# A change to a kernel

A Trainium2 kernel in raw Bass. Each change is traced through the code before it is run; then its result is given, and at the end why.

## The inputs

From the reference program:

~~~python
D_MODEL = 1024
BATCH = 1
SEQ = 512
DEPTH = 2
N_MIXERS = 2
ALPHA = (2 * DEPTH) ** 0.25
BETA = (8 * DEPTH) ** -0.25
LN_EPS = 1e-5
N_A = (DEPTH + 1) // 2
N_B = DEPTH // 2
D_FF = 2816
ML_HEADS = 4
ML_DQK = D_MODEL // (2 * ML_HEADS)
ML_DV = D_MODEL // ML_HEADS
ML_QK = ML_HEADS * ML_DQK
ML_PROJ = 2 * ML_QK + 2 * D_MODEL + 4 * ML_HEADS
CHUNK = 64
HEAD_DIM = 64
N_Q_HEADS = D_MODEL // HEAD_DIM
N_KV_HEADS = 4
GROUP = N_Q_HEADS // N_KV_HEADS
WINDOW = 128
BLOCK = 128
AT_PROJ = (N_Q_HEADS + 2 * N_KV_HEADS) * HEAD_DIM
MASK_VALUE = -1e30
HG_HEADS = 4
HG_DIM = 128
HG_WIDTH = HG_HEADS * HG_DIM
HG_CHUNK = 64
NSA_HEADS = 8
NSA_KV_HEADS = 2
NSA_GROUP = NSA_HEADS // NSA_KV_HEADS
NSA_DIM = 64
NSA_WIDTH = NSA_HEADS * NSA_DIM
NSA_KV_WIDTH = NSA_KV_HEADS * NSA_DIM
CMP_LEN = 32
CMP_STRIDE = 16
CMP_HIDDEN = 256
SLC_LEN = 64
SLC_TOP = 16
SLC_QBLOCK = 32
WINDOW_2 = 512
SWA_QBLOCK = 128
N_BRANCH = 3
MIX_WIDTH = HG_WIDTH + NSA_WIDTH
ROPE_THETA = 10000.0
def setup_inputs(seed=0):
    out = dict(first_inputs(seed))
    for name, value in second_inputs(seed + 1).items():
        if name != "x":
            out[name + "_2"] = value
    return out
def setup_inputs(seed=0):
    import zlib
    import numpy as np
    out = dict(_drawn_inputs(seed))
    spreads = {}
    factors = {'ml_norm_g': 8.0,
     'at_sink': 8.0,
     'hg_lb_logits_2': 8.0,
     'q_gain_2': 7.082,
     'k_gain_2': 7.718,
     'cmp_pe_k_2': 7.852}
    for name, (base, spread) in spreads.items():
        noise = np.random.default_rng([zlib.crc32(name.encode()), seed]).standard_normal(out[name].shape)
        drawn = base * np.exp(spread * noise) if base else spread * noise
        out[name] = __import__('jax').numpy.asarray(drawn.astype(out[name].dtype))
    for name, factor in factors.items():
        out[name] = (out[name] * factor).astype(out[name].dtype)
    return out
~~~

## The kernel

This version passes the check below. Parts that the changes do not touch are left out, as marked.

~~~python
from contextlib import ExitStack
import numpy as np
import concourse.bass as bass
from concourse import mybir
P = 128
T = 512
D = 1024
KD = D // P
FF = 2816
KF = FF // P
ALPHA = 4 ** 0.25
LN_EPS = 1e-5
# ... lines 13 to 29 left out
V_SINK = 112
V_LB = 128
V_HGN = 144
V_QG, V_KG = 146, 148
# ... lines 34 to 38 left out
    one = np.ones((P, P), np.float32)
# ... lines 40 to 57 left out
    seen = np.zeros((P, 4, 32), bool)
# ... lines 59 to 74 left out
def table_spans():
    at, spans = 0, {}
# ... lines 77 to 82 left out
class Queue:
    def __init__(self, sem):
        self.sem = sem
        self.n = 0
        self.items = []
        self.seen = {}
    def wait(self, waits):
        for w in waits:
            if w is None:
                continue
            if isinstance(w, (list, tuple)) and not (len(w) == 2 and isinstance(w[0], str)):
                self.wait(w)
                continue
            sem, value = w
            if self.seen.get(sem, 0) < value:
                self.seen[sem] = value
                self.items.append(("wait", sem, value))
    def put(self, fn, waits, signal=True):
        self.wait(waits)
# ... lines 102 to 105 left out
        self.items.append(("do", fn, self.sem))
        return (self.sem, self.n)
    def play(self, eng, sems):
        for kind, a, b in self.items:
            if kind == "wait":
# ... lines 111 to 115 left out
class Vec(Queue):
    def tt(self, out, a, b, op, *w):
        return self.put(lambda e: e.tensor_tensor(out, a, b, op), w)
    def ts(self, out, a, s1, op0, *w, s2=None, op1=None):
        if op1 is None:
            return self.put(lambda e: e.tensor_scalar(out, a, s1, None, op0), w)
        return self.put(lambda e: e.tensor_scalar(out, a, s1, s2, op0, op1), w)
    def stt(self, out, a, s, b, op0, op1, *w):
        return self.put(lambda e: e.scalar_tensor_tensor(out=out, in0=a, scalar=s, in1=b, op0=op0, op1=op1), w)
    def copy(self, out, a, *w):
        return self.put(lambda e: e.tensor_copy(out, a), w)
# ... lines 127 to 134 left out
    def fill(self, out, v, *w):
        return self.put(lambda e: e.memset(out, v), w)
class Act(Queue):
# ... lines 138 to 141 left out
    def copy(self, out, a, *w):
        return self.put(lambda e: e.activation(out, a, ACT.Copy), w)
class Pe(Queue):
    def mm(self, out, l, r, start, stop, *w, signal=False):
        return self.put(lambda e: e.matmul(out, l, r, start=start, stop=stop), w, signal)
    def turn(self, out, a, ident, *w, signal=False):
        return self.put(lambda e: e.transpose(out, a, ident), w, signal)
class Buf:
    def __init__(self, ap):
        self.ap = ap
        self.free = []
# ... lines 153 to 167 left out
def build(nc, xin, wst, vec, tab, mats_in, out, plan):
    with ExitStack() as ctx:
        def sem(name):
            return ctx.enter_context(nc.semaphore(name))
        def sb(name, shape, dt=F32, scope=ctx):
            return scope.enter_context(nc.sbuf_tensor(name, shape, dt))
        sems = {k: sem("s_" + k) for k in ("pe", "dve", "act", "pool", "out")}
        for i in range(NLD):
            sems[f"ld{i}"] = sem(f"s_ld{i}")
        for i in range(NRAW):
            sems[f"raw{i}"] = sem(f"s_raw{i}")
# ... lines 179 to 197 left out
        def load(dst, src, *w):
            i, n = loads[0] % NLD, loads[0] // NLD
            loads[0] += 1
            sp.wait([w, (f"ld{i}", 16 * n) if n else None])
# ... lines 202 to 209 left out
        def prep(u):
# ... lines 211 to 213 left out
            sp.wait([rawfree.get(u - NRAW)])
# ... lines 215 to 236 left out
        def gemm(kt, hi, lo, out, waits, *w, first=True, last=True, n=None):
            tok = None
            for k in range(kt):
# ... lines 240 to 248 left out
                pe.mm(out, wh, hi(k), a, False, need, waits(k), *(w if k == 0 else ()))
# ... lines 250 to 276 left out
        def spawn(g, now=False):
            if now:
                next(g, None)
            pending.append(g)
# ... lines 281 to 316 left out
        dve.wait([c0])
        act.wait([c0])
        pe.wait([c0])
# ... lines 320 to 322 left out
        class Norm:
# ... lines 324 to 327 left out
            def add(self, k, t):
# ... lines 329 to 341 left out
        def layer_norm(nm, l, scale_next):
# ... lines 343 to 348 left out
            for k in range(KD):
# ... lines 350 to 353 left out
                t = pe.mm(b2.ap, mean1024, s.ap, k == 0, k == KD - 1, a, b2.free if k == 0 else None, signal=True)
# ... lines 355 to 361 left out
            for k in range(KD):
# ... lines 363 to 365 left out
                y = dve.ts(xr[:, k, :], xr[:, k, :], g, ALU.mult, a, n, s2=o, op1=ALU.add)
# ... lines 367 to 372 left out
        def rms_norm(nm, col):
            b = next_bank()
            m = pe.mm(b.ap, mean1024, nm.acc.ap, True, True, nm.tok, b.free, signal=True)
# ... lines 376 to 381 left out
            for k in range(KD):
                g = vc[:, col + k:col + k + 1]
# ... lines 384 to 390 left out
        def residual(k, b, t, by, nm):
            d = dve.stt(xr[:, k, :], b.ap, by, xr[:, k, :], ALU.mult, ALU.add, t, st["xr"][k])
            b.free = [d]
            st["xr"][k] = d
            if nm is not None:
                nm.add(k, d)
        mem_free = []
        def ffn(by, nm):
# ... lines 399 to 402 left out
            free = list(mem_free)
            hready = []
            for j in range(KF):
# ... lines 406 to 411 left out
                a = act.copy(hh[:, j, :], h.ap, d, free)
# ... lines 413 to 421 left out
        def out_proj(nm):
            bs = [next_bank(), next_bank()]
            for f, t in enumerate(pair(*bs)):
                residual(f, bs[f], t, 1.0, nm)
# ... lines 426 to 429 left out
        def to_tokens(dst, src, b, *w):
            for i in range(4):
                t = pe.turn(b.ap[:, i * P:(i + 1) * P], src[:, i * P:(i + 1) * P], ident, *(list(w) + b.free if i == 0 else []), signal=(i == 3))
            c = dve.copy(dst, b.ap.rearrange("p (i f) -> p i f", i=4), t)
# ... lines 434 to 437 left out
        def fence(last=None):
            if last is None:
                last = [(q.sem, q.n) for q in (pe, act, dve, pool) if q.n]
            for q in (pe, act, dve, pool, sp):
                q.wait(list(last))
        def col(c, n=1, rows=slice(0, P)):
            return vc[rows, c:c + n]
        def over(ap, n):
# ... lines 446 to 451 stand in the diff
            st["x"][k] = [a, d]
            return d
        def mlstm():
            fence(mem_free)
            scope = ExitStack()
            def bufs(name, n, shape):
                return [Buf(sb(f"m{name}{i}", shape, F32, scope)) for i in range(n)]
# ... lines 459 to 462 left out
            le, ge, one, mean256 = (tb[:, i * P:(i + 1) * P] for i in range(4))
            ct = table(tb[:, :], "mle", "mean256")
            rows = [sb(f"mr{i}", [64, T], F32, scope) for i in range(3)]
            nM, nm, fx = (r[:, :] for r in rows)
            at = sb("mat", [P, 4 * 64], F32, scope)
            nb, nkb, eb = bufs("n", 2, [P, T]), bufs("nk", 2, [P, T]), bufs("e", 2, [P, T])
            wt, pt = bufs("w", 2, [P, T]), bufs("p", 2, [P, T])
# ... lines 470 to 472 left out
            def gates(b, t):
# ... lines 474 to 477 left out
                a = act.act(g, b.ap, ACT.Identity, t, [x.free for x in four], bias=col(V_GB))
                b.free = [a]
                d = dve.copy(f[0:64, :], g[64:128, :], a)
# ... lines 481 to 483 left out
                d = dve.ts(e2[0:64, :], e2[0:64, :], 1.0, ALU.add, a)
                a = act.act(e1[0:64, :], e2[0:64, :], ACT.Ln, d)
                d = dve.stt(f[0:64, :], f[0:64, :], 0.0, e1[0:64, :], ALU.min, ALU.subtract, a)
                d1 = dve.fill(e2[0:64, :], 1.0)
                yield
                dve.scan(e1[0:32, :], e2[0:32, :], f[0:32, :], ALU.mult, ALU.add, d, d1)
                d = dve.scan(e1[32:64, ::-1], e2[32:64, :], f[32:64, ::-1], ALU.mult, ALU.add)
# ... lines 491 to 493 left out
                d = dve.ts(nM, f[0:64, :], -1.0, ALU.mult, d, s2=1.0, op1=ALU.mult)
# ... lines 495 to 501 left out
                for i in range(4):
                    t = pe.turn(b.ap[:, i * 64:(i + 1) * 64], fx[:, i * P:(i + 1) * P], ident[0:64, 0:64], r, b.free, signal=True)
                done["at"] = act.copy(at[:, :], b.ap[:, 0:256], t)
                b.free = [done["at"]]
                banks.append(b)
                done["rows"] = r
                spawn(bound(0, 0))
            def bound(h, r):
                n = 2 * h + r
                one_row = ident[0:64, 32 * r + h:32 * r + h + 1].broadcast_to([64, P])
                m, nk, e = nb[n % 2], nkb[n % 2], eb[n % 2]
                b = yield from take(banks)
                t = pe.mm(b.ap, one_row, nM, True, True, b.free, done["rows"], signal=True)
                a = act.copy(m.ap[:, :], b.ap, t, m.free)
                yield
                t = pe.mm(b.ap, one_row, nm, True, True, a, signal=True)
# ... lines 518 to 521 left out
                d = dve.tt(blocks(nk.ap[:, :]), blocks(m.ap[:, :]), over(ge if r == 0 else le, 4), ALU.add, a, nk.free, ct)
                done["b", n] = (a, a2, d)
            def mix(h):
                need = [("q", h), ("k", h), ("v", h, 0), ("v", h, 1), "at"]
# ... lines 526 to 528 left out
                for r in range(2):
# ... lines 530 to 532 left out
                    if n < 7:
                        spawn(bound((n + 1) // 2, (n + 1) % 2))
                    a, a2, d = done["b", n]
                    m, e, nk = nb[n % 2], eb[n % 2], nkb[n % 2]
                    acc = None
                    for i, s in enumerate(range(4) if r == 0 else range(3, -1, -1)):
                        lo, hi = (s * P, T) if r == 0 else (0, (s + 1) * P)
                        b = yield from take(banks)
                        w, p = wt[i % 2], pt[i % 2]
                        t = pe.mm(b.ap[:, lo:hi], k.ap[:, s * P:(s + 1) * P], q.ap[:, lo:hi], True, True, b.free, done["q", h], done["k", h], signal=True)
                        bias = at[:, s * 64 + 32 * r + h:s * 64 + 32 * r + h + 1]
                        x = act.act(w.ap[:, s * P:(s + 1) * P], nk.ap[:, s * P:(s + 1) * P], ACT.Exp, d, done["at"], w.free, bias=bias)
# ... lines 545 to 563 left out
                    spawn(finish(h, r, acc, e, a2, t))
                    yield
            def finish(h, r, acc, e, a2, t):
                s1 = yield from take(temps)
                x = act.act(s1.ap, acc[2].ap, ACT.Abs, t, s1.free)
                acc[2].free = [x]
                banks.append(acc[2])
                y = dve.tt(s1.ap, s1.ap, e.ap[:, :], ALU.max, x, a2)
                e.free = [y]
                y = dve.recip(s1.ap, s1.ap, y)
                for c in range(2):
                    o = hs[:, 2 * h + c, :]
                    if r == 0:
                        y2 = dve.tt(o, acc[c].ap, s1.ap, ALU.mult, y)
                        done["h", 2 * h + c] = y2
                        acc[c].free = [y2]
                    else:
                        s = yield from take(temps)
                        y2 = dve.tt(s.ap, acc[c].ap, s1.ap, ALU.mult, y, s.free)
                        acc[c].free = [y2]
                        g = pool.tt(o, o, s.ap, ALU.add, y2, done["h", 2 * h + c])
# ... lines 585 to 587 left out
                s1.free = [y2]
                temps.append(s1)
# ... lines 590 to 597 left out
                pe.mm(b.ap, mean256, hs[:, 2 * h, :], True, False, w, b.free)
                t = pe.mm(b.ap, mean256, hs[:, 2 * h + 1, :], False, True, signal=True)
# ... lines 600 to 607 left out
                for c in range(2):
                    t = pe.mm(b.ap, mean256, ss[c].ap, c == 0, c == 1, a, b.free, signal=True)
                s, s2 = ss
                s2.free = [t]
                temps.append(s2)
                a = act.act(s.ap, b.ap, ACT.Sqrt, t, bias=col(V_EPS))
# ... lines 614 to 616 left out
                for c in range(2):
                    i = 2 * h + c
                    done["n", i] = dve.stt(hs[:, i, :], hs[:, i, :], col(V_MNG + i), s.ap, ALU.mult, ALU.mult, r)
                s.free = [done["n", i]]
                temps.append(s)
            def copied(b, t, dst, scale, key):
                done[key] = act.act(dst.ap[:, :], b.ap, ACT.Copy, t, dst.free, scale=scale)
                b.free = [done[key]]
            for h in range(4):
                bs = [next_bank(2), next_bank(2)]
                if h == 0:
                    tg, t = pair(*bs)
                    spawn(gates(bs[0], tg), now=True)
                    copied(bs[1], t, qb[0], 1.0, ("q", 0))
                    b = next_bank(2)
                    copied(b, project(b), kb[0], P ** -0.5, ("k", 0))
                else:
                    copied(bs[0], project(bs[0]), qb[h % 2], 1.0, ("q", h))
                    copied(bs[1], project(bs[1]), kb[h % 2], P ** -0.5, ("k", h))
                for c in range(2):
# ... lines 637 to 639 left out
                    spawn(transposed(v, v.ap[:, :, c * P:(c + 1) * P], b, t, banks, temps, done, ("v", h, c)), now=True)
# ... lines 641 to 643 left out
                spawn(mix(h))
# ... lines 645 to 657 left out
                    done["m", c] = dve.tt(hs[:, c, :], hs[:, c, :], og[:, c, :], ALU.mult, done["n", c], done["o", c])
                d = store_parts(c, hs[:, c, :], done["m", c], st["xused"])
            st["ticks"] = (3,)
            scope.close()
            mem_free[:] = [d, st["x"][7]]
        def window():
# ... lines 664 to 683 stand in the diff
                s = tmp[c % 2]
                a = act.copy(s.ap, b.ap, t, s.free)
                b.free = [a]
                t, d = to_tokens(vt[:, :, c * P:(c + 1) * P], s.ap, bank[4 + c % 2], a)
                s.free = [t]
            for c in range(8):
                b = next_bank()
# ... lines 691 to 697 stand in the diff
            stage = {}
            def first(n):
                t, i = units[n]
# ... lines 701 to 715 stand in the diff
                    d = dve.stt(s.ap[:, g, 0:w], dist[:, at:at + w], -slope, b.ap[:, 0:w], ALU.mult, ALU.add, stage[n], s.free)
                    b.free = [d]
                nm, sums, es = m.ap[:, 0:2], m.ap[:, 2:4], m.ap[:, 4:6]
                d = dve.maxneg(nm, s.ap[:, :, 0:w], d, m.free)
                d = dve.tt(nm, nm, nsink[:, 2 * t:2 * t + 2], ALU.min, d)
                d2 = dve.tt(es, nm, col(V_SINK + 2 * t, 2), ALU.add, d)
                for g in range(2):
                    a = act.act(p.ap[:, g, 0:w], s.ap[:, g, 0:w], ACT.Exp, d, p.free, bias=nm[:, g:g + 1], total=sums[:, g:g + 1])
                s.free = [a]
# ... lines 725 to 738 stand in the diff
                        x = pe.turn(b.ap[:, j * P:(j + 1) * P], p.ap[:, g, j * P:(j + 1) * P], ident, stage[n], b.free, signal=(j == nk - 1))
                    if g:
                        z = dve.copy(y.ap[:, g, 0:nk * P], b.ap[:, 0:nk * P], x, y.free)
                    else:
                        z = act.copy(y.ap[:, g, 0:nk * P], b.ap[:, 0:nk * P], x, y.free)
                    b.free = [z]
                    stage[n, g] = z
                p.free = [x]
            def fourth(n):
                t, i = units[n]
                j0, j1 = max(0, i - 1), min(3, i + 1)
                b, y = bank[6 + t % 2], pt[n % 2]
                for g in range(2):
                    for j in range(j0, j1 + 1):
                        at = (t // 4) * P + 64 * g
                        x = pe.mm(b.ap[64 * g:64 * g + 64, i * P:(i + 1) * P], vt[:, j, at:at + 64],
                                  y.ap[:, g, (j - j0) * P:(j - j0 + 1) * P], j == j0, j == j1, stage[n, g],
                                  b.free, signal=(g == 1 and j == j1))
                y.free = [x]
                if i == 3:
                    b.free = [store_parts(t, b.ap, x, st["xused"])]
                    b.free += st["x"][t]
            for n in range(len(units) + 3):
# ... lines 762 to 771 stand in the diff
            def __init__(self, l, hres, scope, banks, temps):
                self.l, self.hres, self.banks, self.temps = l, hres, banks, temps
                def bufs(name, n, shape):
                    return [Buf(sb(f"h{name}{l}{i}", shape, F32, scope)) for i in range(n)]
                self.q, self.k, self.b = bufs("q", 2, [P, T]), bufs("k", 2, [P, T]), bufs("b", 2, [P, T])
# ... lines 777 to 781 left out
                self.ct = table(tb[:, :], "lv16", "keep")
# ... lines 783 to 786 left out
                l0, l1 = col(V_LB, 4), col(V_LB + 4, 4)
# ... lines 788 to 792 left out
                d = dve.tt(c[3], c[1], c[2], ALU.add, a)
# ... lines 794 to 796 left out
                d = dve.tt(c[5], c[4], c[5], ALU.add, d)
                d = dve.tt(c[6], c[4 + l], c[4], ALU.subtract, d)
                self.lb_ok = dve.ts(c[7], c[6], -1.0, ALU.mult, d, s2=1.0, op1=ALU.add)
                self.chain = [dve.fill(x.ap[:, :], 0.0) for x in self.ad]
# ... lines 801 to 803 left out
            def project(self, h):
                q, k, bb, v = self.q[h % 2], self.k[h % 2], self.b[h % 2], self.v[h % 2]
                bs = [next_bank(2), next_bank(2)]
                ts = pair(*bs) if h == 0 else (project(bs[0]), project(bs[1]))
                b, t = bs[0], ts[0]
# ... lines 809 to 811 left out
                b, t = bs[1], ts[1]
                a = act.act(bb.ap[:, :], b.ap, ACT.Sigmoid, t, bb.free)
                b.free = [a]
                d = dve.ts(bb.ap[:, :], bb.ap[:, :], self.c[7][:, h:h + 1], ALU.mult, a, self.lb_ok, s2=self.c[6][:, h:h + 1], op1=ALU.add)
                self.done["k", h] = dve.ts(k.ap[:, :], bb.ap[:, :], -1.0, ALU.mult, d, k.free, s2=1.0, op1=ALU.add)
# ... lines 817 to 819 left out
                self.done["b", h] = dve.scan(bb.ap[:, :], self.keep, bb.ap[:, :], ALU.mult, ALU.add, a, self.ct)
                spawn(transposed(v, v.ap[:, :, :], b, t, self.banks, self.temps, self.done, ("v", h)), now=True)
# ... lines 822 to 825 left out
                spawn(self.mix(h))
            def mix(self, h):
                for half in (64, 32, 16, 8, 4, 2, 1):
                    x = yield from take(self.x)
                    spawn(self.level(h, half, x))
                    yield
                spawn(self.level(h, 0, None))
# ... lines 833 to 835 left out
                spawn(self.between(h, x, x2))
                while self.count[h] < 9 or ("v", h) not in self.done:
                    yield
                spawn(self.values(h))
            def level(self, h, half, x):
# ... lines 841 to 844 left out
                if half:
# ... lines 846 to 851 left out
                    d1 = dve.tt(qq.ap[:, :], q.ap[:, :], x.ap[:, :], ALU.mult, a, self.done["q", h], qq.free)
                    d2 = pool.tt(ek.ap[:, :], k.ap[:, :], x.ap[:, :], ALU.mult, a, self.done["k", h], ek.free)
                    x.free = [d1, d2]
                    self.x.append(x)
                    kx, qx, w = ek.ap, qq.ap, [d1, d2]
# ... lines 857 to 860 left out
                if half >= 32:
                    for i in range(T // (2 * half)):
                        lo = 2 * half * i
                        r = lo % P
                        t = pe.mm(pb.ap[r:r + half, lo + half:lo + 2 * half], kx[:, lo:lo + half], qx[:, lo + half:lo + 2 * half],
                                  True, True, w, pb.free, signal=True)
                else:
                    for i in range(4):
                        t = pe.mm(pb.ap[:, i * P:(i + 1) * P], kx[:, i * P:(i + 1) * P], qx[:, i * P:(i + 1) * P],
                                  True, True, w, pb.free, signal=(i == 3))
# ... lines 871 to 876 left out
                if half >= 32:
                    for r in range(0, P, 2 * half):
                        y = dve.copy(v4(pd.ap[:, :])[r:r + half, :, r + half:r + 2 * half], v4(pb.ap)[r:r + half, :, r + half:r + 2 * half],
                                     t, free, self.chain[h % 2])
                        self.chain[h % 2] = y
                else:
                    y = dve.pick(v4(pd.ap[:, :]), over(self.mask[half], 4), v4(pb.ap), t, free, self.chain[h % 2], self.ct)
# ... lines 884 to 887 left out
            def between(self, h, x, x2):
# ... lines 889 to 898 left out
                d1 = pool.tt(ek.ap[:, 0:384], k.ap[:, 0:384], x.ap[:, 0:384], ALU.mult, a0, ek.free)
                d2 = dve.tt(qq.ap[:, 0:384], q.ap[:, P:T], x2.ap[:, 0:384], ALU.mult, a, qq.free)
                d3 = pool.ts(ek.ap[:, 384:T], ek.ap[:, 0:P], lbs[:, 33:34], ALU.mult, d1, a, s2=1.0, op1=ALU.mult)
                d4 = dve.ts(qq.ap[:, 384:T], qq.ap[:, 256:384], lbs[:, 34:35], ALU.mult, d2, s2=1.0, op1=ALU.mult)
                x.free = x2.free = [d3, d4]
                self.x += [x, x2]
                self.done["lbs"] = [d3, d4]
# ... lines 906 to 911 left out
                for bi, at, kx, qx in pairs:
                    o = (b0, b1)[bi]
                    t = pe.mm(o.ap[:, at * P:(at + 1) * P], kx, qx, True, True, d3, d4, o.free, signal=True)
# ... lines 915 to 918 left out
                y1 = act.copy(po.ap[:, 0:384], b0.ap[:, 0:384], t, po.free)
                self.off[h] = act.copy(po.ap[:, 384:768], b1.ap[:, 0:384], t)
# ... lines 921 to 923 left out
            def values(self, h):
                pd, po, vt = self.ad[h % 2], self.ao[0], self.v[h % 2]
# ... lines 926 to 928 left out
                for j in range(4):
                    v = vt.ap[:, j, :]
                    t = pe.mm(ob.ap[:, j * P:(j + 1) * P], v, pd.ap[:, j * P:(j + 1) * P], j == 0, j == 3, w, ob.free, signal=True)
                    if j < 3:
                        t = pe.mm(ob.ap[:, (j + 1) * P:T], v, po.ap[:, off[j][0]:off[j][1]], False, False, signal=True)
                for x in (pd, po, vt, self.q[h % 2], self.k[h % 2], self.b[h % 2]):
# ... lines 935 to 942 left out
                t2 = pe.mm(mb.ap, self.mean128, s.ap, True, True, a, mb.free, self.ct, signal=True)
                yield
                a = act.act(r.ap, mb.ap, ACT.Sqrt, t2, r.free, bias=col(V_EPS + 1))
# ... lines 946 to 952 left out
                d = dve.stt(self.hres[:, h, :], s.ap, col(V_HGN + self.l), self.hres[:, h, :], ALU.mult, ALU.mult, d, self.done["g", h])
# ... lines 954 to 956 left out
        def transposed(dbuf, dst, b, t, banks, temps, done, key):
            s = yield from take(temps)
            a = act.copy(s.ap, b.ap, t, s.free)
# ... lines 960 to 962 left out
            for i in range(4):
                t = pe.turn(pb.ap[:, i * P:(i + 1) * P], s.ap[:, i * P:(i + 1) * P], ident, a, pb.free, signal=(i == 3))
# ... lines 965 to 967 left out
            c = dve.copy(dst, pb.ap.rearrange("p (i f) -> p i f", i=4), t, dbuf.free)
            pb.free = [c]
            banks.append(pb)
            done[key] = c
        class Attention:
# ... lines 973 to 979 stand in the diff
                self.mats = sb(f"nm{l}", [P, 2, 160], F32, scope)
                self.xx = sb(f"nx{l}", [P, 16, 62], F32, scope)
# ... lines 982 to 988 stand in the diff
                self.le, self.rotm, self.mean64, self.cneg, self.cone = (tb[:, i * P:(i + 1) * P] for i in range(5))
                self.ct = [table(tb[:, :], "le", "sin"), load(self.mats[:, :, :], mats_in[l].rearrange("c p n -> p c n"))]
                self.cos, self.sin = tb[:, 5 * P:5 * P + T], tb[:, 5 * P + T:]
                self.qg = dve.ts(self.st1[:, 0:1], col(V_QG + l), 0.125, ALU.mult, s2=1.0, op1=ALU.mult)
                self.done = {}
            def head_norm(self, dst, src, gain, c, s, n, t, b, home, key):
                s0 = yield from take(self.temps)
                s1 = yield from take(self.temps)
                a = act.act(s0.ap[:, 0:n], src, ACT.Square, t, s0.free)
                yield
                b2 = yield from take(self.banks)
                m = pe.mm(b2.ap[:, 0:n], self.mean64, s0.ap[:, 0:n], True, True, a, b2.free, self.ct, signal=True)
                yield
                a = act.act(s1.ap[:, 0:n], b2.ap[:, 0:n], ACT.Sqrt, m, s1.free, bias=col(V_EPS + 1))
                b2.free = [a]
                self.banks.append(b2)
                d = dve.recip(s1.ap[:, 0:n], s1.ap[:, 0:n], a)
                d = dve.stt(s0.ap[:, 0:n], src, gain, s1.ap[:, 0:n], ALU.mult, ALU.mult, d, m, self.qg)
                b.free = [d]
                if home is not None:
                    home.append(b)
# ... lines 1010 to 1021 stand in the diff
            def compress(self, c):
                while ("cfree", c) not in self.done:
                    yield
                used = self.done["cfree", c]
                d = self.done["c", c]
                for g in range(2):
                    rg = slice(64 * g, 64 * g + 64)
                    src = self.cc[rg, c, :].rearrange("p (n c) -> p c n", c=16)
                    pos = self.mats[rg, c, 0:32]
                    for par in range(2):
                        for up in range(2):
                            o = self.xx[64 * par:64 * par + 64, 8 * up:8 * up + 8, 31 * g:31 * g + 31]
                            y = dve.tt(o, src[:, par::2, up:up + 31], along(pos[:, 16 * up + par:16 * up + 16:2], 31), ALU.add, d, used, self.ct)
                    yield
                a = act.copy(self.xxh[:, :, :], self.xx[:, :, :], y, used)
                y = dve.tt(self.xxl[:, :, :], self.xx[:, :, :], f32(self.xxh[:, :, :]), ALU.subtract, a, used)
                self.done["x", c] = [a, y]
            def plain(self, c):
                b = next_bank(2)
                t = project(b)
                self.done["c", c] = act.copy(self.cc[:, c, :], b.ap, t)
                b.free = [self.done["c", c]]
# ... lines 1044 to 1050 stand in the diff
                spawn(self.freed(b, self.q[:, c, :], self.st1[:, 0:1], t, ("q", c)), now=True)
            def freed(self, b, dst, gain, t, key):
                s = yield from take(self.temps)
                a = act.copy(s.ap, b.ap, t, s.free)
                b.free = [a]
                yield from self.head_norm(dst, s.ap, gain, self.cos, self.sin, T, a, s, self.temps, key)
            def value(self, c):
                b = next_bank(2)
                t = project(b)
                spawn(transposed(Buf(None), self.vt[:, c, :, :], b, t, self.banks, self.temps, self.done, ("v", c)), now=True)
            def gates(self):
                b = next_bank(2)
                t = project(b)
                spawn(self.gate_task(b, t), now=True)
            def gate_task(self, b, t):
# ... lines 1066 to 1070 left out
                for i in range(4):
                    t = pe.turn(pb.ap[:, i * 32:(i + 1) * 32], s.ap[0:32, i * P:(i + 1) * P], ident[0:32, 0:32], a, pb.free, signal=(i == 3))
# ... lines 1073 to 1075 left out
                self.done["gt"] = dve.copy(self.gt[:, :, :], pb.ap[:, 0:P].rearrange("p (i f) -> p i f", f=32)[:, :, 0:24], t)
                pb.free = [self.done["gt"]]
                self.banks.append(pb)
            def hidden(self, c):
# ... lines 1080 to 1090 left out
                spawn(self.second_layer(c, h))
            def second_layer(self, c, h):
                yield
                b = yield from take(self.banks)
                w2 = self.mats[:, c, 32:160].rearrange("p (h f) -> p h f", h=2)
                for g in range(2):
                    for hh in range(2):
# ... lines 1098 to 1104 stand in the diff
                a = act.copy(s.ap[:, 0:31], b.ap[:, 0:31], t, s.free)
                b.free = [a]
                self.banks.append(b)
                yield
                b = yield from take(self.banks)
                t = pe.turn(b.ap[0:31, 0:P], s.ap[:, 0:31], ident, a, b.free, signal=True)
                s.free = [t]
                self.temps.append(s)
                yield
                self.done["vcm"] = dve.copy(self.vcm[0:31, :], b.ap[0:31, 0:P], t)
# ... lines 1115 to 1136 stand in the diff
                for u in range(4):
                    y = dve.tt(p3[:, 4 * u:4 * u + 4, :], s3[:, 4 * u:4 * u + 4, :], cn, ALU.add, x)
                b.free = [y]
                m, s = nmx[:, 16 * hf:16 * hf + 16], sm[:, 16 * hf:16 * hf + 16]
                y = dve.maxneg(m, p3, y)
                y = dve.tt(p3, p3, along(m, 31), ALU.add, y)
                a = act.act(p3, p3, ACT.Exp, y)
                y = dve.put(lambda e, s=s, p3=p3: e.tensor_reduce(s, p3, AX, ALU.add), [a])
                y = dve.recip(s, s, y)
                for u in range(4):
                    head = 4 * hf + u
                    w = dve.tt(s[:, 4 * u:4 * u + 4], s[:, 4 * u:4 * u + 4], gt[:, :, 3 * head], ALU.mult, y, gt_ok)
                y = dve.tt(p3, p3, along(s, 31), ALU.mult, w)
                c1 = cone.rearrange("p (i n) -> p i n", n=32)[:, :, 0:31]
                for u in range(4):
                    y2 = dve.tt(p3[:, 4 * u:4 * u + 4, :], p3[:, 4 * u:4 * u + 4, :], c1, ALU.mult, y)
                for u in range(4):
                    b = bank[4 + u]
                    for i in range(4):
# ... lines 1156 to 1162 stand in the diff
            def first(n):
# ... lines 1164 to 1178 stand in the diff
                for br in range(2):
                    a = act.act(p.ap[:, br, 0:w], two[:, br, 0:w], ACT.Exp, d, p.free, bias=nm[:, br:br + 1], total=sums[:, br:br + 1])
                for b in pair:
# ... lines 1182 to 1194 stand in the diff
                        x = pe.turn(b.ap[:, j * P:(j + 1) * P], p.ap[:, br, j * P:(j + 1) * P], ident, stage[n], b.free, signal=(j == i))
                    w = (i + 1) * P
                    z = (dve if br else act).copy(y.ap[:, br, 0:w], b.ap[:, 0:w], x, y.free)
                    b.free = [z]
                    stage[n, br] = z
                p.free = [x]
            def fourth(n):
                t, g, i = units[n]
                b, y = bank[6 + t % 2], pt[n % 2]
                o = b.ap[64 * g:64 * g + 64, i * P:(i + 1) * P]
                pe.mm(o, vcm[0:31, 64 * g:64 * g + 64], pct[0:31, 16 * g + 4 * t + i, :], True, False, b.free)
                for br in range(2):
                    for j in range(i + 1):
                        end = br == 1 and j == i
                        x = pe.mm(o, vt[:, br, j, 64 * g:64 * g + 64], y.ap[:, br, j * P:(j + 1) * P], False, end, stage[n, br], signal=end)
                y.free = [x]
# ... lines 1211 to 1224 stand in the diff
            hres = sb(f"hres{l}", [P, 4, T], F32, outer)
            banks, temps = bank[2:8], tmp[0:5]
            o = Attention(l, outer, banks, temps)
            scope = ExitStack()
            hg = Hgrn(l, hres, scope, banks, temps)
# ... lines 1230 to 1235 left out
            spawn(o.compress(0))
# ... lines 1237 to 1244 left out
            spawn(o.compress(1))
# ... lines 1246 to 1264 left out
        for step in plan:
# ... lines 1266 to 1281 left out
            elif kind == "rms":
                nm = Norm(True)
                for k in range(KD):
                    nm.add(k, st["xr"][k])
# ... lines 1286 to 1309 left out
        for k in range(KD):
            sp.wait([st["xr"][k]])
            sp.items.append(("dma", lambda e, k=k: e.dma_start(outs[:, k, :], xr[:, k, :]), "out"))
        sp.items.append(("wait", "out", 16 * KD))
        block = ctx.enter_context(nc.Block())
        @block.sync
        def _(e):
            for kind, a, b in sp.items:
                if kind == "wait":
# ... lines 1319 to 1393 left out
def vectors(inp):
# ... lines 1395 to 1402 left out
    for q, at in enumerate((0, 64, 32, 96)):
# ... lines 1404 to 1406 left out
    for l in range(2):
# ... lines 1408 to 1410 left out
        for b in range(3):
            v[:, V_KG + 4 * l + b] = np.tile(inp["k_gain_2"][l, b], 2)
# ... lines 1413 to 1444 left out
~~~

## The check

Each version is built for the chip and then run in the instruction-level simulator with its race detector on. The run must end, and the outputs must be finite and agree with the reference within bounds. A version can fail by a data race, a semaphore race, a deadlock, NaN or inf, wrong values, a read of memory that it has not written, or a refusal by the build. The simulator fills memory that was never written with NaN and refuses most reads of bytes that still belong to an earlier tile. The race detector takes semaphore waits and drains, with what follows from them, as order. Queue order serves between TensorE's matmuls and transposes, except in the row-tile case below; on another engine it does not order a compute instruction's write after an earlier compute instruction's read, whatever the distance. It also counts as data races, when nothing orders them, two engines on one PSUM bank and 32-partition quadrant, reads included; two matmuls from different row tiles of one tiling mode into one bank and quadrant; and two Pool instructions in which different Q7 cores both read or both write the same 16 partitions, the cores being counted from each operand's start partition. A wait on an engine's compute instruction covers its earlier compute instructions. Most reads of SBUF or PSUM bytes last written under another tensor's name are refused, padding included.

## Change 1, to the kernel above

~~~diff
--- before.py
+++ after.py
@@ -446,6 +446,10 @@
             return ap[:, None, :].broadcast_to([ap.shape[0], n, ap.shape[1]])
         def along(ap, n):
             return ap[:, :, None].broadcast_to([ap.shape[0], ap.shape[1], n])
+        def zeros(places):
+            for x in places:
+                t = pool.fill(x, 0.0, (pool.sem, pool.n))
+            return t
         def store_parts(k, src, *w):
             a = act.copy(xh[:, k, :], src, *w)
             d = dve.tt(xl[:, k, :], src, f32(xh[:, k, :]), ALU.subtract, a, *w)
@@ -664,20 +668,22 @@
             fence(mem_free)
             scope = ExitStack()
             q = sb("wq", [P, 8, T], F32, scope)
-            kk = sb("wk", [P, 2, T], F32, scope)
+            kz = sb("wk", [P, 2, 2, T], F32, scope)
+            zero = zeros([kz[64 - 64 * g:128 - 64 * g, g, :, :] for g in range(2)])
             vt = sb("wv", [P, 4, 2 * P], F32, scope)
             dist = sb("wd", [P, 3 * P], F32, scope)
             ct = table(dist[:, :], "dist")
             sx = [Buf(sb(f"ws{i}", [P, 2, 3 * P], F32, scope)) for i in range(2)]
-            pp = [Buf(sb(f"wp{i}", [P, 2, 3 * P], F32, scope)) for i in range(2)]
+            pp = [Buf(sb(f"wp{i}", [P, 2, 3 * P], F32, scope)) for i in range(3)]
             pt = [Buf(sb(f"wt{i}", [P, 2, 3 * P], F32, scope)) for i in range(2)]
             nsink = sb("wns", [P, 16], F32, scope)
-            small = [Buf(sb(f"wm{i}", [P, 16], F32, scope)) for i in range(2)]
+            small = [Buf(sb(f"wm{i}", [P, 16], F32, scope)) for i in range(3)]
             ns = dve.ts(nsink[:, :], col(V_SINK, 16), -1.0, ALU.mult, s2=1.0, op1=ALU.mult)
             bs = [next_bank(), next_bank()]
             ts = pair(*bs)
             for c in range(2):
-                bs[c].free = [act.copy(kk[:, c, :], bs[c].ap, ts[c])]
+                bs[c].free = [act.copy(kz[0:64, 0, c, :], bs[c].ap[0:64, :], ts[c]),
+                              dve.copy(kz[64:128, 1, c, :], bs[c].ap[64:128, :], ts[c])]
             for c in range(2):
                 b = next_bank()
                 t = project(b)
@@ -691,7 +697,7 @@
                 t = project(b)
                 a = act.act(q[:, c, :], b.ap, ACT.Copy, t, scale=0.125)
                 b.free = [a]
-            pe.wait([a, d])
+            pe.wait([a, d, zero])
             dve.wait([ct, ns])
             mark('win mix')
             units = [(t, i) for t in range(8) for i in range(4)]
@@ -701,15 +707,15 @@
                 j0, j1 = max(0, i - 1), min(3, i + 1)
                 for g in range(2):
                     b = bank[2 * (n % 2) + g]
-                    x = pe.mm(b.ap[:, 0:(j1 - j0 + 1) * P], q[64 * g:64 * g + 64, t, i * P:(i + 1) * P],
-                              kk[64 * g:64 * g + 64, t // 4, j0 * P:(j1 + 1) * P], True, True, b.free, signal=True)
+                    x = pe.mm(b.ap[:, 0:(j1 - j0 + 1) * P], q[:, t, i * P:(i + 1) * P],
+                              kz[:, g, t // 4, j0 * P:(j1 + 1) * P], True, True, b.free, signal=True)
                 stage[n] = x
             def second(n):
                 t, i = units[n]
                 j0, j1 = max(0, i - 1), min(3, i + 1)
                 w = (j1 - j0 + 1) * P
                 at = (j0 - i + 1) * P
-                s, p, m = sx[n % 2], pp[n % 2], small[n % 2]
+                s, p, m = sx[n % 2], pp[n % 3], small[n % 3]
                 for g in range(2):
                     slope = float(np.float32(2.0 ** (-8.0 * (WIN_ORDER[2 * t + g] + 1) / 16)))
                     b = bank[2 * (n % 2) + g]
@@ -725,14 +731,14 @@
                 a = act.act(es, es, ACT.Exp, d2)
                 d = dve.tt(sums, sums, es, ALU.add, a)
                 d = dve.recip(sums, sums, d)
-                for g in range(2):
-                    d2 = dve.ts(p.ap[:, g, 0:w], p.ap[:, g, 0:w], sums[:, g:g + 1], ALU.mult, d, s2=1.0, op1=ALU.mult)
-                m.free = [d2]
-                stage[n] = d2
+                d2 = dve.ts(p.ap[:, 0, 0:w], p.ap[:, 0, 0:w], sums[:, 0:1], ALU.mult, d, s2=1.0, op1=ALU.mult)
+                d3 = pool.ts(p.ap[:, 1, 0:w], p.ap[:, 1, 0:w], sums[:, 1:2], ALU.mult, d, s2=1.0, op1=ALU.mult)
+                m.free = [d2, d3]
+                stage[n] = [d2, d3]
             def third(n):
                 t, i = units[n]
                 nk = min(3, i + 1) - max(0, i - 1) + 1
-                p, y = pp[n % 2], pt[n % 2]
+                p, y = pp[n % 3], pt[n % 2]
                 for g in range(2):
                     b = bank[4 + g]
                     for j in range(nk):
@@ -762,10 +768,10 @@
                 if n < len(units):
                     first(n)
                     second(n)
-                if 0 <= n - 1 < len(units):
-                    third(n - 1)
+                if 0 <= n - 3:
+                    fourth(n - 3)
                 if 0 <= n - 2 < len(units):
-                    fourth(n - 2)
+                    third(n - 2)
             scope.close()
             mem_free[:] = b.free
         class Hgrn:
@@ -973,7 +979,7 @@
             def __init__(self, l, scope, banks, temps):
                 self.l, self.banks, self.temps = l, banks, temps
                 self.q = sb(f"nq{l}", [P, 4, T], F32, scope)
-                self.ks = sb(f"nk{l}", [P, 2, T], F32, scope)
+                self.kz = sb(f"nk{l}", [P, 2, 2, T], F32, scope)
                 self.vt = sb(f"nv{l}", [P, 2, 4, P], F32, scope)
                 self.cc = sb(f"nc{l}", [P, 2, T], F32, scope)
                 tb = sb(f"ntb{l}", [P, 5 * P + 2 * T], F32, scope)
@@ -982,7 +988,8 @@
                 self.xxh = sb(f"nxh{l}", [P, 16, 62], F32R, scope)
                 self.xxl = sb(f"nxl{l}", [P, 16, 62], F32R, scope)
                 self.hid = sb(f"nh{l}", [P, 2, 62], F32, scope)
-                self.kc = sb(f"nkc{l}", [P, 32], F32, scope)
+                self.kc = sb(f"nkc{l}", [P, 2, 32], F32, scope)
+                self.zero = zeros([x for g in range(2) for x in (self.kz[64 - 64 * g:128 - 64 * g, g, :, :], self.kc[64 - 64 * g:128 - 64 * g, g, :])])
                 self.vcm = sb(f"nvc{l}", [32, P], F32, scope)
                 self.gt = sb(f"ng{l}", [P, 4, 24], F32, scope)
                 self.st1 = sb(f"ns{l}", [P, 80], F32, scope)
@@ -1010,12 +1017,15 @@
                 yield
                 b3 = yield from take(self.banks)
                 m = pe.mm(b3.ap[:, 0:n], self.rotm, s0.ap[:, 0:n], True, True, d, b3.free, signal=True)
-                d1 = pool.tt(dst, s0.ap[:, 0:n], c, ALU.mult, d, self.ct)
+                d1 = pool.tt(s0.ap[:, 0:n], s0.ap[:, 0:n], c, ALU.mult, m, self.ct)
                 yield
                 d2 = dve.tt(s1.ap[:, 0:n], b3.ap[:, 0:n], s, ALU.mult, m, self.ct)
                 b3.free = [d2]
                 self.banks.append(b3)
-                d = dve.tt(dst, dst, s1.ap[:, 0:n], ALU.add, d1, d2)
+                if isinstance(dst, list):
+                    d = [dve.tt(dst[g], s0.ap[64 * g:64 * g + 64, 0:n], s1.ap[64 * g:64 * g + 64, 0:n], ALU.add, d1, d2) for g in range(2)]
+                else:
+                    d = dve.tt(dst, s0.ap[:, 0:n], s1.ap[:, 0:n], ALU.add, d1, d2)
                 s0.free = s1.free = [d]
                 self.temps += [s0, s1]
                 self.done[key] = d
@@ -1044,7 +1054,7 @@
             def key(self, c):
                 b = next_bank(2)
                 t = project(b)
-                spawn(self.freed(b, self.ks[:, c, :], col(V_KG + 4 * self.l + 1 + c), t, ("k", c)), now=True)
+                spawn(self.freed(b, [self.kz[64 * g:64 * g + 64, g, c, :] for g in range(2)], col(V_KG + 4 * self.l + 1 + c), t, ("k", c)), now=True)
             def query(self, c):
                 b = next_bank(2)
                 t = project(b)
@@ -1098,7 +1108,7 @@
                         t = pe.mm(b.ap[64 * g:64 * g + 64, 0:31], w2[:, hh, :], self.hid[:, hh, 31 * g:31 * g + 31], hh == 0, hh == 1, h, b.free, self.ct, signal=True)
                 self.done["hid"] = t
                 if c == 0:
-                    yield from self.head_norm(self.kc[:, 0:31], b.ap[:, 0:31], col(V_KG + 4 * self.l), self.cos[:, 31::16], self.sin[:, 31::16], 31, t, b, self.banks, "kc")
+                    yield from self.head_norm([self.kc[64 * g:64 * g + 64, g, 0:31] for g in range(2)], b.ap[:, 0:31], col(V_KG + 4 * self.l), self.cos[:, 31::16], self.sin[:, 31::16], 31, t, b, self.banks, "kc")
                     return
                 yield
                 s = yield from take(self.temps)
@@ -1115,22 +1125,21 @@
                 b.free = [self.done["vcm"]]
                 self.banks.append(b)
         def attend(o, scope):
-            l, q, ks, vt, kc, vcm, gt, st1, le, cneg, cone = o.l, o.q, o.ks, o.vt, o.kc, o.vcm, o.gt, o.st1, o.le, o.cneg, o.cone
+            l, q, kz, vt, kc, vcm, gt, st1, le, cneg, cone = o.l, o.q, o.kz, o.vt, o.kc, o.vcm, o.gt, o.st1, o.le, o.cneg, o.cone
             pc = sb(f"npc{l}", [P, 32, 31], F32, scope)
             pct = sb(f"npt{l}", [32, 32, P], F32, scope)
-            pp = [Buf(sb(f"np{l}{i}", [P, 2, T], F32, scope)) for i in range(2)]
+            pp = [Buf(sb(f"np{l}{i}", [P, 2, T], F32, scope)) for i in range(3)]
             pt = [Buf(sb(f"nt{l}{i}", [P, 2, T], F32, scope)) for i in range(2)]
-            small = [Buf(sb(f"nsm{l}{i}", [P, 16], F32, scope)) for i in range(2)]
+            small = [Buf(sb(f"nsm{l}{i}", [P, 16], F32, scope)) for i in range(3)]
             gt_ok = o.done["gt"]
             mark('cmp att')
             nmx, sm = st1[:, 8:40], st1[:, 40:72]
             for hf in range(2):
                 b = bank[hf]
-                rg = slice(64 * hf, 64 * hf + 64)
                 for t in range(4):
                     for i in range(4):
                         at = 4 * t + i
-                        x = pe.mm(b.ap[:, 32 * at:32 * at + 31], q[rg, t, i * P:(i + 1) * P], kc[rg, 0:31], True, True, b.free, signal=True)
+                        x = pe.mm(b.ap[:, 32 * at:32 * at + 31], q[:, t, i * P:(i + 1) * P], kc[:, hf, 0:31], True, True, b.free, signal=True)
                 p3 = pc[:, 16 * hf:16 * hf + 16, :]
                 s3 = b.ap.rearrange("p (u n) -> p u n", n=32)[:, :, 0:31]
                 cn = cneg.rearrange("p (i n) -> p i n", n=32)[:, :, 0:31]
@@ -1156,7 +1165,7 @@
                         x = pe.turn(b.ap[0:31, i * P:(i + 1) * P], p3[:, 4 * u + i, :], ident, y2, b.free, signal=True)
                     z = act.copy(pct[0:31, 16 * hf + 4 * u:16 * hf + 4 * u + 4, :], b.ap[0:31, :].rearrange("p (i f) -> p i f", i=4), x)
                     b.free = [z]
-            pe.wait([z])
+            pe.wait([z, o.zero])
             mark('att')
             units = [(t, g, i) for t in range(4) for i in range(4) for g in range(2)]
             stage = {}
@@ -1164,15 +1173,15 @@
                 t, g, i = units[n]
                 for br in range(2):
                     b = bank[2 * (n % 2) + br]
-                    stage[n] = pe.mm(b.ap[:, 0:(i + 1) * P], q[64 * g:64 * g + 64, t, i * P:(i + 1) * P],
-                                     ks[64 * g:64 * g + 64, br, 0:(i + 1) * P], True, True, b.free, signal=True)
+                    stage[n] = pe.mm(b.ap[:, 0:(i + 1) * P], q[:, t, i * P:(i + 1) * P],
+                                     kz[:, g, br, 0:(i + 1) * P], True, True, b.free, signal=True)
             def second(n):
                 t, g, i = units[n]
                 head = t + 4 * g
                 w = (i + 1) * P
                 two = ps[:, 2 * (n % 2):2 * (n % 2) + 2, :]
                 pair = (bank[2 * (n % 2)], bank[2 * (n % 2) + 1])
-                p, m = pp[n % 2], small[n % 2]
+                p, m = pp[n % 3], small[n % 3]
                 nm, sums = m.ap[:, 0:2], m.ap[:, 2:4]
                 d = dve.tt(two[:, :, i * P:w], two[:, :, i * P:w], over(le, 2), ALU.add, stage[n])
                 d = dve.maxneg(nm, two[:, :, 0:w], d, m.free)
@@ -1182,13 +1191,13 @@
                     b.free = [a]
                 d = dve.recip(sums, sums, a)
                 d = dve.tt(sums, sums, gt[:, i, 3 * head + 1:3 * head + 3], ALU.mult, d)
-                for br in range(2):
-                    d2 = dve.ts(p.ap[:, br, 0:w], p.ap[:, br, 0:w], sums[:, br:br + 1], ALU.mult, d, s2=1.0, op1=ALU.mult)
-                m.free = [d2]
-                stage[n] = d2
+                d2 = dve.ts(p.ap[:, 0, 0:w], p.ap[:, 0, 0:w], sums[:, 0:1], ALU.mult, d, s2=1.0, op1=ALU.mult)
+                d3 = pool.ts(p.ap[:, 1, 0:w], p.ap[:, 1, 0:w], sums[:, 1:2], ALU.mult, d, s2=1.0, op1=ALU.mult)
+                m.free = [d2, d3]
+                stage[n] = [d2, d3]
             def third(n):
                 t, g, i = units[n]
-                p, y = pp[n % 2], pt[n % 2]
+                p, y = pp[n % 3], pt[n % 2]
                 for br in range(2):
                     b = bank[4 + br]
                     for j in range(i + 1):
@@ -1211,14 +1220,14 @@
                 if i == 3 and g == 1:
                     b.free = [store_parts(4 + t, b.ap, x, st["xused"])]
                     b.free += st["x"][4 + t]
-            for n in range(len(units) + 2):
+            for n in range(len(units) + 3):
                 if n < len(units):
                     first(n)
                     second(n)
-                if 0 <= n - 2:
-                    fourth(n - 2)
-                if 0 <= n - 1 < len(units):
-                    third(n - 1)
+                if 0 <= n - 3:
+                    fourth(n - 3)
+                if 0 <= n - 2 < len(units):
+                    third(n - 2)
         def nsa(l):
             fence(mem_free)
             outer = ExitStack()
~~~

### Trace

1. The hunks, in order.
 - `zeros(places)`: Pool fills, each waiting on `(pool.sem, pool.n)`.
 - Window setup: `kk` [P,2,T] becomes `kz` [P,2,2,T] with zeroed opposite halves. `pp` and `small` go from 2 to 3 slots. K evacuation is split between ACT and DVE.
 - `pe.wait([a, d, zero])`.
 - Window `first`: contraction over 128 partitions against `kz[:, g, ...]`. `second`: slots `n % 3`, with half of the scaling on Pool.
 - Window `third` and loop: `pp[n % 3]`, then `fourth(n-3)` before `third(n-2)`.
 - Attention constructor: `ks` becomes `kz`, `kc` becomes [P,2,32], and zeros are added.
 - `head_norm`: Pool product now in place in `s0`, with a list destination possible. `key` and `second_layer` pass lists.
 - `attend`: names, 3 slots, full-height matmuls, `pe.wait([z, o.zero])`, split scaling, loop of +3.

2. `zeros` in the window. For g=0 the slice is `kz[64:128, 0]`; for g=1 it is `kz[0:64, 1]`. Could the fills race with other Pool instructions, since cores are counted from the start partition? Fill g=0 starts at 64, so cores 0–3 write partitions 64–127, where a full-height instruction uses cores 4–7. That fill waits for all earlier Pool work. Fill g=1 waits for fill g=0 and starts at 0, where cores 0–3 hold their usual partitions. A later full-height Pool instruction sits behind the wait that fill g=1 made, so only the g=1 fill may still run beside it, with agreeing cores. In Attention the list order is kz-high, kc-high, kz-low, kc-low, so the last is again low and every high fill is waited for. Closed. With `pool.n` = 0 the test `self.seen.get(sem, 0) < value` adds no wait.

3. Who owned the `kz` bytes before the fill? `fence(mem_free)` makes `pool` wait first. After `mlstm`, `mem_free` is `[d, st["x"][7]]`: the last stores, downstream of the final norm, the PE means and the Pool sums. The `mem_free` that `ffn` leaves is not printed. The `dist` and `tb` table loads rely on that same fence, which orders the sync queue and Pool alike.

4. K evacuation. ACT reads `bs[c].ap[0:64]` while DVE reads `[64:128]`. Is that a bank conflict? The Trainium skill's PSUM page makes the unit bank × 32-partition quadrant: ACT has quadrants 0–1 and DVE 2–3. Both tokens go into `bs[c].free`. PE's `a` is the last q activation, later on ACT than the `kz` copies. Its `d` comes from `to_tokens`, later on DVE. `zero` covers both fills. All of `kz` is written under its own name before `first(0)`.

5. Values in the window scores. Head g has q in partitions 64g to 64g+63, and `kz[:, g]` is K there and 0 elsewhere. `q[:, c, :]` is written at full height, so the extra products are finite × 0. The index `t // 4` is kept. The row tiles disappear from these matmuls, leaving nothing to collide there.

6. Window schedule by hand.
 - n=0: first and second 0 use pp0. n=1: unit 1 uses pp1. n=2: unit 2 uses pp2, then `third(0)` reads pp0 into pt0.
 - n=3: `second(3)` needs pp0, and `p.free` was set by `third(0)` at n=2. Then `fourth(0)` reads pt0 and `third(1)` fills pt1.
 - n=4: `fourth(1)` reads pt1, then `third(2)` overwrites pt0 with `y.free` from `fourth(0)`.
 - n=17: pp2 is written after `third(14)` at n=16; `fourth(14)` precedes `third(15)`.
 - n=34: `fourth(31)` only; `third(31)` ran at n=33. All 32 units finish.
 
 The new order fourth-before-third is sound because each `third(n-2)` meets the `free` of `fourth(n-4)`, issued one trip earlier.

7. Pool scaling. `d3` waits on the reciprocal `d`. That waited through the es sum on ACT's last activation, which covers both Exp writes to `p` and `sums`. Could DVE or ACT overwrite `small` while Pool reads it? `m.free = [d2, d3]` is waited on by `maxneg`; ACT writes `sums` only after a later DVE token, so the order carries over. `third` waits on `stage[n]`, a list of two tuples. `wait` recurses because `w[0]` is not a string. Operands are all SBUF, legal for Pool, and a pointer-scalar `pool.ts` already exists in `between`.

8. End of window. `mem_free[:] = b.free` takes the enclosing `b`, a q projection bank whose index is not printed. Could Pool's last `d3` be outstanding later? Its result is read by `third(31)`, then `fourth(31)`, then `store_parts(7, ...)`. Work that follows from the layer output depends on that store, so it is covered along the data path.

9. `head_norm`. PE reads `s0` for the rotation; Pool then overwrites `s0` in place. Write after read? `pool.tt` now waits on `m`, which is that matmul, and `m` had waited on the `stt` producing `s0`. DVE's `s1` overwrite also waits on `m`, which follows the `stt` that read `s1`. The final adds wait on `d1` and `d2`. Their SBUF inputs both start at 64g, so quadrants agree. `s0.free = s1.free = [d]` may be a nested list, and `wait` flattens it. The temps are held no longer than before.

10. The cmp attention reads `kc[:, hf, 0:31]` before `pe.wait([z, o.zero])`. Is the zero half ordered and written? The `kc` write on DVE waits on `d1`, a Pool instruction queued after all constructor fills; a wait on it covers them. PE's wait for the `kc` key lies in left-out lines, but PE cannot read the new halves of `kc` without the one it always needed. If it is on the `kc` token or a later DVE one, the zeros come with it. Column 31 is never read. The angle slices `31::16` give 31 columns, matching.

11. `attend` loop. The schedule is that of step 6, with 32 units and 35 trips. `first` uses `kz[:, g, br, ...]`, written by `key(c)` as `kz[64g.., g, c]`, so br = c agrees. `gt` scaling precedes both halves. Bank 6 + t%2 is unchanged; start clears bits only on the 64g quadrants, after earlier i groups there are complete. All waits point to tokens already emitted, so no cycle forms.

12. Space. The window scope is 16384+8192+4096+1536+6144+9216+6144+64+192 = 51968 bytes, up by 7232. The Attention outer scope gains 4096+128, and attend gains 4096+64 more, 8384 in all. Persistent buffers, `ffn` and much of `Hgrn` are left out, so the peak cannot be formed. This is the remaining uncertainty.

13. Weighing. No fault was found. The riskiest new accesses are the partition-64 Pool fills, closed by `t = pool.fill(x, 0.0, (pool.sem, pool.n))` and the high-then-low order, and the in-place `s0` product, closed by its wait on `m`. The unseen SBUF total is the main way to fail. The forecast is a pass.

Verdict before the run: it passes the check (chance of passing: 84 in 100).

### Result

The version passed the check.

## Why change 1 passed

A near version failed with a data race:

~~~text
RaceCondition: Serialization hazard (Pool instruction with Q7 core 4 writing SBUF partitions 64-79 then Pool instruction with Q7 core 0 writing SBUF partitions 64-79): the earlier instruction is Pool instruction #93 and engine Pool is only synchronized with Pool instructions through #85 when the current instruction issues; two Q7 cores both reading, or both writing, the same 16 SBUF partitions at the same time can corrupt data and hang the Pool engine (seen on trn2 hardware). Make the Pool engine wait for the earlier instruction's completion before it issues the current one.
Earlier instruction:
[cut]
~~~

From that version to this one:

~~~diff
--- before.py
+++ after.py
@@ -447,4 +447,8 @@
         def along(ap, n):
             return ap[:, :, None].broadcast_to([ap.shape[0], ap.shape[1], n])
+        def zeros(places):
+            for x in places:
+                t = pool.fill(x, 0.0, (pool.sem, pool.n))
+            return t
         def store_parts(k, src, *w):
             a = act.copy(xh[:, k, :], src, *w)
@@ -666,5 +670,5 @@
             q = sb("wq", [P, 8, T], F32, scope)
             kz = sb("wk", [P, 2, 2, T], F32, scope)
-            zero = [pool.fill(kz[64 - 64 * g:128 - 64 * g, g, :, :], 0.0) for g in range(2)]
+            zero = zeros([kz[64 - 64 * g:128 - 64 * g, g, :, :] for g in range(2)])
             vt = sb("wv", [P, 4, 2 * P], F32, scope)
             dist = sb("wd", [P, 3 * P], F32, scope)
@@ -986,5 +990,5 @@
                 self.hid = sb(f"nh{l}", [P, 2, 62], F32, scope)
                 self.kc = sb(f"nkc{l}", [P, 2, 32], F32, scope)
-                self.zero = [pool.fill(x, 0.0) for g in range(2) for x in (self.kz[64 - 64 * g:128 - 64 * g, g, :, :], self.kc[64 - 64 * g:128 - 64 * g, g, :])]
+                self.zero = zeros([x for g in range(2) for x in (self.kz[64 - 64 * g:128 - 64 * g, g, :, :], self.kc[64 - 64 * g:128 - 64 * g, g, :])])
                 self.vcm = sb(f"nvc{l}", [32, P], F32, scope)
                 self.gt = sb(f"ng{l}", [P, 4, 24], F32, scope)
~~~

The weakest place is the Pool fill that starts at partition 64. In a Pool compute instruction the Q7 cores are counted from the operand's start partition. That is the checker's stated rule, and the message shows it. The fill of `kz[64:128, 0]` therefore writes partitions 64-79 with core 0, while a full-height Pool write uses core 4 there. Pool queue order does not hold the cores back; the Trainium skill's GPSIMD page says consecutive Pool instructions are no barrier between cores.

The near version used `pool.fill(x, 0.0)` with no wait. Its message has core 4 in #93, then core 0 on the same partitions, with Pool synchronized only through #85. The second instruction must be a start-64 fill. Which of the window or `Attention` sites it was is not named; #93 is likely earlier full-height work.

In the passing version `t = pool.fill(x, 0.0, (pool.sem, pool.n))` makes each fill wait for the latest signalled Pool instruction, and so for the earlier ones. The order matters afterwards: the last fill starts at 0, and its wait covers every high fill, so a later full-height instruction can only overlap fills whose core mapping agrees. The hazard is real on trn2, as the message says; the simulator pass itself proves nothing about the chip.

The trace in hindsight. The forecast was right. Step 2 decided it: it set cores 0–3 against cores 4–7 on partitions 64–127 and closed it with the wait and the high-then-low order. Recounted: the window scope is 51968 bytes, up 7232, and the Attention and attend growth is 8384; `third(31)` falls at n=33 and `fourth(31)` at n=34. Steps 3, 8, 10 and 12 rest partly on left-out lines: the `mem_free` of `ffn`, the work between the window and the next owner of its memory, PE's wait on the `kc` key, and the total space. The pass settles these doubts for the check.

To carry over. When a change adds a Pool instruction on a partial partition range starting away from 0, count the Q7 cores from its start partition and check for a completion wait against Pool neighbours, before and after, that touch the same partitions from another start.
